# A change to a kernel

A Trainium2 kernel in raw Bass. Each change is traced through the code before it is run; then its result is given, and at the end why.

## The inputs

From the reference program:

~~~python
D_MODEL = 1024
BATCH = 1
SEQ = 512
DEPTH = 2
N_A = DEPTH // 2
N_B = DEPTH - N_A
HEAD_DIM = 64
MEM_LEN = 256
N_MEM_HEADS = 4
MEM_WIDTH = N_MEM_HEADS * HEAD_DIM
MIX_WIDTH = D_MODEL - MEM_WIDTH
CONV_CH = MIX_WIDTH
CONV_WIDTH = 31
N_FOX_HEADS = MIX_WIDTH // HEAD_DIM
D_FF = 2816
FFN_CONV_WIDTH = 3
BLOCK_Q = 128
RMS_EPS = 1e-6
LN_EPS = 1e-5
ROPE_THETA = 10000.0
N_SB_HEADS = D_MODEL // (2 * HEAD_DIM)
N_DSA_HEADS = D_MODEL // (2 * HEAD_DIM)
N_IDX_HEADS = 4
IDX_DIM = 64
DSA_TOPK_MAX = 256
N_DIFF_HEADS = D_MODEL // (2 * HEAD_DIM)
DIFF_DIM = HEAD_DIM
D_FF_2 = ((-(-8 * D_MODEL // 3)) + 255) // 256 * 256
SB_W = N_SB_HEADS * HEAD_DIM
DSA_W = N_DSA_HEADS * HEAD_DIM
EVEN_SPLITS = (SB_W, SB_W, SB_W, DSA_W, HEAD_DIM, HEAD_DIM, N_IDX_HEADS * IDX_DIM, IDX_DIM, N_IDX_HEADS)
EVEN_IN = sum(EVEN_SPLITS)
EVEN_OUT = SB_W + DSA_W
DIFF_W = N_DIFF_HEADS * 2 * DIFF_DIM
N_EVEN = (DEPTH + 1) // 2
N_ODD = DEPTH // 2
ALPHA = (2 * DEPTH) ** 0.25
def setup_inputs(seed=0):
    out = dict(first_inputs(seed))
    for name, value in second_inputs(seed + 1).items():
        if name != "x":
            out[name + "_2"] = value
    return out
def setup_inputs(seed=0):
    import zlib
    import numpy as np
    out = dict(_drawn_inputs(seed))
    spreads = {}
    factors = {'b_glu': 3.468,
     'ln_b': 3.742,
     'g_kv': 2.741,
     'g_mem': 8.0,
     'b_mod_2': 4.014,
     'lam_q1_2': 6.522,
     'lam_k1_2': 5.073,
     'lam_q2_2': 4.9,
     'lam_k2_2': 8.0,
     'subln_g_2': 22.841,
     'b_dw_f': 3.641}
    for name, (base, spread) in spreads.items():
        noise = np.random.default_rng([zlib.crc32(name.encode()), seed]).standard_normal(out[name].shape)
        drawn = base * np.exp(spread * noise) if base else spread * noise
        out[name] = jnp.asarray(drawn.astype(out[name].dtype))
    for name, factor in factors.items():
        out[name] = (out[name] * factor).astype(out[name].dtype)
    return out
~~~

## The kernel

This version passes the check below. Parts that the changes do not touch are left out, as marked.

~~~python
import itertools
import math
from contextlib import ExitStack
import concourse.bass as bass
from concourse import mybir
F32 = mybir.dt.float32
F32R = mybir.dt.float32r
B16 = mybir.dt.bfloat16
I32 = mybir.dt.int32
ACT = mybir.ActivationFunctionType
ALU = mybir.AluOpType
AX = mybir.AxisListType
P = 128
D = 1024
KD = D // P
# ... lines 16 to 18 left out
DH = 64
CONV = 768
NCONV = CONV // P
# ... lines 22 to 39 left out
SLOT = KD * STRIP
SLOTS = 3
DMA_SCRATCH = 2048
MOD_SLOTS = 2
MOD_STRIP = 1024
MOD_PARTS = 12
# ... lines 46 to 50 left out
def build(nc, a, out):
    ctx = ExitStack()
    with ctx:
# ... lines 54 to 56 left out
        raw = sb("raw", [P, 2, SLOT])
        wH = sb("wH", [P, SLOTS, SLOT], F32R)
# ... lines 59 to 65 left out
        before = sb("before", [P, P])
# ... lines 67 to 165 left out
            gate = sb("gate", [P, SEQ], F32, main)
# ... lines 167 to 200 left out
        def at(t, k, lo=0, hi=SEQ):
            return t[:, k, lo:hi] if isinstance(k, int) else t[:, bass.ds(k, 1), lo:hi].rearrange("p a n -> p (a n)")
        def span(t, lo, n):
            return t[:, :, lo:lo + n] if isinstance(lo, int) else t[:, :, bass.ds(lo, n)]
# ... lines 205 to 212 left out
                first = self.count
                self.count += n
                return first
        def sem(name):
            return ctx.enter_context(nc.semaphore(name))
# ... lines 218 to 224 stand in the diff
        mod_landed = [sem("mod_landed%d" % u) for u in range(MOD_SLOTS)]
        mod_free = [sem("mod_free%d" % u) for u in range(MOD_SLOTS)]
        out_written, affine_in = sem("out_written"), sem("affine_in")
        weights_high, weights_low = Signal("weights_high", "act"), Signal("weights_low", "dve")
        bank_read = [Signal("bank_read%d" % b, "pool") for b in range(RING)]
# ... lines 230 to 255 left out
        parts, lows = Signal("parts", "dve"), Signal("lows", "dve")
# ... lines 257 to 274 left out
                pass
        no_errands = NoErrands()
        class Strip:
            made = []
            landed = [0, 0]
            def __init__(self, form, kt, pieces, width, tokens, gain):
                self.n, self.slot, self.part = len(Strip.made), len(Strip.made) % 2, len(Strip.made) % SLOTS
                Strip.made.append(self)
                self.form, self.kt, self.pieces, self.width, self.tokens, self.gain = form, kt, pieces, width, tokens, gain
                Strip.landed[self.slot] += 16 * len(pieces)
                self.all_landed = Strip.landed[self.slot]
                wide = -(-tokens // (2 * P)) if form == "B" else -(-width // P)
                self.tiles = [Tile(self, f) for f in range(wide)]
                self.size = kt * width
# ... lines 289 to 296 stand in the diff
            def __init__(self, strip, f):
                self.strip, self.f = strip, f
                self.bank = next(Tile.ring)
                self.slot = len(Tile.made) % 4
                Tile.made.append(self)
                self.done = tile_done.reserve(1) + 1
                self.free = bank_read[self.bank].reserve(1)
                self.read = self.free + 1
            def groups(self):
                st = self.strip
                if st.form == "A":
                    def operands(wp, hp, k, lo=self.f * P):
                        return wp[:, st.part, k * st.width + lo:k * st.width + lo + P], hp[:, k, 0:st.tokens]
                    yield ps[:, self.bank, 0:st.tokens], operands
                else:
                    for j in range(2):
                        def operands(wp, hp, k, lo=(2 * self.f + j) * P):
                            return hp[:, k, lo:lo + P], wp[:, st.part, k * st.width:k * st.width + st.width]
                        yield ps[:, self.bank, j * st.width:j * st.width + st.width], operands
        def split_high(act, n):
            if n >= len(Strip.made):
                return
            st = Strip.made[n]
            act.wait_ge(raw_landed[st.slot], st.all_landed)
            if n >= SLOTS:
                act.wait_ge(tile_done.sem, Strip.made[n - SLOTS].tiles[-1].done)
            if st.gain is None:
                last = act.activation(wH[:, st.part, 0:st.size], raw[:, st.slot, 0:st.size], ACT.Copy)
            else:
                for k in range(st.kt):
# ... lines 327 to 343 stand in the diff
            st = Strip.made[n]
            dve.wait_ge(weights_high.sem, START + n + 1)
            if st.gain is None:
                last = dve.tensor_tensor(wL[:, st.part, 0:st.size], raw[:, st.slot, 0:st.size], wH[:, st.part, 0:st.size].bitcast(F32),
                                         ALU.subtract)
            else:
                for k in range(st.kt):
                    part = slice(k * st.width, k * st.width + st.width)
                    last = dve.scalar_tensor_tensor(wL[:, st.part, part], raw[:, st.slot, part], col(st.gain[0], st.gain[1] + k),
                                                    wH[:, st.part, part].bitcast(F32), ALU.mult, ALU.subtract)
            last.then_inc(weights_low.sem, 1)
        class Run:
            def __init__(self, form, count, kt, pieces, take, width=STRIP, tokens=SEQ, gain=None, order=None, lead=0):
                self.form, self.kt, self.take, self.lead = form, kt, take, lead
                self.strips = [Strip(form, kt, pieces(s), width, tokens, gain(s) if gain else None) for s in range(count)]
# ... lines 359 to 363 left out
            def tile_steps(self, pe, tile, srcH, srcL):
                n, last_group = tile.strip.n, None
                pe.wait_ge(bank_read[tile.bank].sem, tile.free)
                pe.wait_ge(weights_high.sem, START + n + 1)
                groups = list(tile.groups())
                for dst, operands in groups:
                    for t, (wp, hp) in enumerate(((wH, srcH), (wH, srcL), (wL, srcH))):
                        if t == 2:
                            pe.wait_ge(weights_low.sem, START + n + 1)
                        for k in range(self.kt):
                            left, right = operands(wp, hp, k)
                            last = pe.matmul(dst, left, right, start=(t == 0 and k == 0), stop=(t == 2 and k == self.kt - 1))
                        if t == 2 and dst is groups[-1][0]:
                            last.then_inc(tile_done.sem, 1)
                        yield
            def multiply_gated(self, pe, pair, srcH, srcL, gate):
                tiles = [t for st in pair for t in st.tiles]
                into = {t: next(t.groups()) for t in tiles}
                order = self.order or list(range(self.kt))
                together = self.kt - 2
                def high(tile, k):
                    dst, operands = into[tile]
                    pe.matmul(dst, *operands(wH, srcH, k), start=(k == order[0]), stop=False)
# ... lines 387 to 389 left out
                def low(tile, k):
                    dst, operands = into[tile]
                    return pe.matmul(dst, *operands(wH, srcL, k), start=False, stop=(k == order[-1]))
# ... lines 393 to 398 left out
                for some, i, new in rounds + [(tiles, i, True) for i in range(lead, together)]:
                    k = order[i]
                    if new:
                        gate.high(pe, k)
                    for tile in some:
# ... lines 404 to 416 stand in the diff
                    if i:
                        if new:
                            gate.low(pe, order[i - 1])
                        for tile in some:
                            low(tile, order[i - 1])
# ... lines 422 to 455 left out
        def columns(w, lo, n, k0=0, kt=KD):
            return span(w.rearrange("(k p) c -> p k c", p=P)[:, k0:k0 + kt, :], lo, n)
        def plain(w, lo=0, k0=0, kt=KD):
            return lambda s: [(0, STRIP, columns(w, s * STRIP + lo, STRIP, k0, kt))]
# ... lines 460 to 471 left out
        class Take:
# ... lines 473 to 477 left out
            def scalar(self, act):
                for s, st in self.numbered():
                    split_high(act, st.n + 2)
# ... lines 481 to 483 left out
            def vector(self, dve):
                for s, st in self.numbered():
                    split_low(dve, st.n + 2)
# ... lines 487 to 501 left out
        class TakeCopy(Take):
            def __init__(self, dst, scale=1.0):
                self.dst, self.scale = dst, scale
            def scalar_take(self, act, s, st):
                tile = st.tiles[0]
                act.wait_ge(tile_done.sem, tile.done)
                act.activation(self.dst[:, 2 * s, :], ps[:, tile.bank, :], ACT.Copy, scale=self.scale).then_inc(bank_read[tile.bank].sem, 1)
# ... lines 509 to 512 left out
        class TakeByScalar(Take):
            def __init__(self, dst, n=SEQ, first=0, scale=1.0):
                self.dst, self.n, self.first, self.scale = dst, n, first, scale
            def scalar_tile(self, act, tile):
                act.wait_ge(tile_done.sem, tile.done)
                act.activation(self.dst[:, self.first + tile.f, 0:self.n], ps[:, tile.bank, 0:self.n], ACT.Copy, scale=self.scale
# ... lines 519 to 526 left out
        class TakeValues(Take):
# ... lines 528 to 533 left out
            def scalar_tile(self, act, tile):
                if tile.f == 0:
                    to, values = self.halves(tile)
                    act.wait_ge(tile_done.sem, tile.done)
                    act.activation(to, values, ACT.Copy).then_inc(bank_read[tile.bank].sem, 1)
            def vector_tile(self, dve, tile):
                if tile.f == 1:
                    to, values = self.halves(tile)
                    dve.wait_ge(tile_done.sem, tile.done)
                    dve.tensor_copy(to, values).then_inc(bank_read[tile.bank].sem, 1)
        class TakeScaledValues(Take):
            def __init__(self, dst, root):
                self.dst, self.root = dst, root
            def scalar_tile(self, act, tile):
# ... lines 548 to 550 left out
                for j in range(2):
                    t = 2 * tile.f + j
                    last = act.activation(self.dst[:, t, s * w:s * w + w], ps[:, tile.bank, j * w:j * w + w], ACT.Copy,
                                          scale=rstd_col[:, t:t + 1])
                last.then_inc(bank_read[tile.bank].sem, 1)
        class TakeMemV(Take):
            def __init__(self, layer):
                self.layer = layer
            def scalar_tile(self, act, tile):
                act.wait_ge(tile_done.sem, tile.done)
                act.activation(memV[:, 2 * self.layer:2 * self.layer + 2, :], ps[:, tile.bank, 0:2 * MEM].rearrange("p (t c) -> p t c", t=2),
                               ACT.Copy).then_inc(bank_read[tile.bank].sem, 1)
        class TakeRope(Take):
# ... lines 564 to 580 left out
            def vector_tile(self, dve, tile):
                n, to = self.number(tile), self.dst(tile.strip.s, tile.f)
# ... lines 583 to 588 left out
                dve.tensor_tensor(to, to, tmpA[:, tile.slot, :], ALU.add).then_inc(rotated.sem, 1)
            def ready(self, pe, tile):
                pe.wait_ge(rotated.sem, self.turned0 + self.number(tile) + 1)
        class TakeSparse(TakeRope):
# ... lines 593 to 599 left out
            def scalar_tile(self, act, tile):
                if (tile.strip.s, tile.f) in self.ROPED:
                    super().scalar_tile(act, tile)
                else:
                    act.wait_ge(tile_done.sem, tile.done)
                    act.activation(angle[:, 0, :], ps[:, tile.bank, :], ACT.Copy).then_inc(bank_read[tile.bank].sem, 1)
# ... lines 606 to 609 left out
            def copy_keys(self, act):
# ... lines 611 to 614 left out
                act.activation(spK[DH:P, 0, :], spK[0:DH, 0, :], ACT.Copy).then_inc(sparse_keys.sem, 1)
            def keys_ready(self, pe):
                pe.wait_ge(sparse_keys.sem, self.keys0 + 1)
        class TakeResidual(Take):
# ... lines 619 to 628 left out
            def scalar_take(self, act, s, st):
# ... lines 630 to 635 left out
                for tile in st.tiles:
# ... lines 637 to 639 left out
                    act.activation(tmpA[:, tile.slot, :], x, ACT.Square).then_inc(squares.sem, 1)
# ... lines 641 to 687 left out
        class TakeLast(TakeResidual):
# ... lines 689 to 696 left out
            def scalar_take(self, act, s, st):
                if s == 1:
                    act.wait_ge(affine_in, 16 * 2 * QT)
                    act.activation(affine_high[:, :], affine_rows[:, :], ACT.Copy).then_inc(affine_split.sem, 1)
                if s == KD // 2 - 1:
                    fetch_root(act)
                for tile in st.tiles:
# ... lines 704 to 706 left out
                    act.activation(tmpA[:, tile.slot, :], x, ACT.Square).then_inc(squares.sem, 1)
                    if k < KD - 1:
                        act.activation(yT[:, k, :], x, ACT.Copy, scale=col(self.weight[0], self.weight[1] + k)).then_inc(weighted.sem, 1)
# ... lines 710 to 806 left out
        class TakeFF(Take):
# ... lines 808 to 821 left out
            def scalar(self, act):
# ... lines 823 to 825 left out
                for s in range(self.count + 1):
# ... lines 827 to 840 left out
                    if s:
                        act.wait_ge(ff_prod.sem, self.prod0 + s)
                        act.activation(gH[:, s - 1, :], ff_tmp[:, v, :], ACT.Copy).then_inc(ff_high.sem, 1)
# ... lines 844 to 880 left out
            def scalar_plain(self, act):
                for s, st in self.numbered():
# ... lines 883 to 887 left out
                    act.activation(gH[:, s, :], ff_tmp[:, s % 2, :], ACT.Copy).then_inc(ff_high.sem, 1)
# ... lines 889 to 914 left out
        def spread_quarters(pe, bank, src, row=0):
# ... lines 916 to 956 left out
        class NormParts(Parts):
# ... lines 958 to 995 left out
            def scalar(self, act):
                act.wait_ge(summed.sem, self.summed0 + 1)
                if self.bname:
                    act.activation(quarter_mean, ps[:, 6, 0:P], ACT.Copy).then_inc(means.sem, 1)
# ... lines 1000 to 1004 left out
                for k in range(KD):
                    act.wait_ge(parts.sem, self.part0 + k + 1)
# ... lines 1007 to 1028 left out
            def vector(self, dve):
# ... lines 1030 to 1051 left out
                for k in range(KD):
                    dve.scalar_tensor_tensor(xT[:, k, :], xT[:, k, :], col(self.gname, self.k0 + k), ps[:, 7, :],
                                             ALU.mult, ALU.mult).then_inc(parts.sem, 1)
# ... lines 1055 to 1154 left out
        class Mixed(Stage):
# ... lines 1156 to 1211 left out
            def logits(self, pe, t):
# ... lines 1213 to 1217 left out
                if not used:
                    for signal, count in self.first_use.get(bank, ()):
                        pe.wait_ge(signal.sem, count)
                if qt == 0:
                    pair.ready(pe)
                for hh in range(2):
                    lo = hh * DH
# ... lines 1225 to 1244 left out
            def value(self, pe, t):
# ... lines 1246 to 1249 left out
                if qt == 0:
                    used = [e for e in range(n) if self.outs[e] == self.outs[n]]
                    if not used:
                        for signal, count in self.first_use.get(self.outs[n], ()):
                            pe.wait_ge(signal.sem, count)
# ... lines 1255 to 1259 left out
                for k in range(blocks):
                    for hh in range(pair.heads):
                        lo, rows = (0, P) if pair.blend else (hh * DH, DH)
# ... lines 1263 to 1270 left out
            def tensor(self, pe):
                for signal, count in self.before:
                    pe.wait_ge(signal.sem, count)
                fill, units = self.filling(pe), len(self.units)
                for s in range(self.slots):
                    half = -(-self.steps[s] // 2)
                    logits_wait, turns_wait = self.busy.get(s, (0, 0))
                    if s in self.busy and self.norm:
                        signal, count = self.norm.free[1]
                        pe.wait_ge(signal.sem, count)
# ... lines 1281 to 1311 left out
            def scalar(self, act):
                units = len(self.units)
                for s in range(self.slots + 1):
# ... lines 1315 to 1320 left out
                    if s < units:
                        n, pair, qt = self.units[s]
                        seen, bank = self.seen(s), self.bank(s)
                        for hh in range(2):
                            c = self.mine(s) + hh
                            act.wait_ge(max_in.sem, self.max0 + 2 * s + hh + 1)
                            to = self.prob(s, hh)[:, 0:seen]
# ... lines 1328 to 1404 left out
            def take_scalar(self, act, n):
                act.wait_ge(value_in.sem, self.value0 + QT * n + QT)
                if self.norm is None:
                    act.activation(gH[:, self.pairs[n].out, :], self.out(n), ACT.Copy).then_inc(highs.sem, 1)
# ... lines 1409 to 1427 left out
        class HeadNorm:
# ... lines 1429 to 1443 left out
            def mean(self, pe, batch):
                if batch == 0:
                    for signal, count in self.free:
                        pe.wait_ge(signal.sem, count)
# ... lines 1448 to 1464 left out
            def take_scalar(self, act, n, product):
                act.activation(difQ[:, n, :], product, ACT.Copy).then_inc(heads_taken.sem, 1)
# ... lines 1467 to 1471 left out
            def high(self, act, n):
                act.wait_ge(normed.sem, self.normed0 + n + 1)
                act.activation(gH[:, n, :], difK[:, n, :], ACT.Copy).then_inc(highs.sem, 1)
# ... lines 1475 to 1530 left out
        class Tokens:
# ... lines 1532 to 1541 left out
            def scale(self, dve):
                for t, (src, to) in enumerate(self.tiles):
# ... lines 1544 to 1547 left out
                    dve.tensor_scalar(to, src, tok_inv[:, c:c + 1], None, ALU.mult).then_inc(normed.sem, 1)
        GAINS = 2 * KD
        class TokenGate:
# ... lines 1551 to 1572 left out
            def take_high(self, act, k):
                act.wait_ge(turned_heads.sem, self.turned0 + k + 1)
                act.activation(hH[:, k, :], ps[:, 6 + k % 2, :], ACT.Copy, scale=col("g_mix", k)).then_inc(highs.sem, 1)
            def take_low(self, dve, k):
                dve.wait_ge(highs.sem, self.high0 + k + 1)
                dve.scalar_tensor_tensor(hL[:, k, :], ps[:, 6 + k % 2, :], col("g_mix", k), hH[:, k, :].bitcast(F32), ALU.mult, ALU.subtract
                                         ).then_inc(lows.sem, 1)
        class RawTurn:
# ... lines 1581 to 1583 left out
            def steps(self, pe):
                for k in range(KD):
# ... lines 1586 to 1589 left out
                    yield
            def take(self, act, k):
                act.wait_ge(turned_heads.sem, self.turned0 + k + 1)
                act.activation(xT[:, k, :], ps[:, 6 + k % 2, :], ACT.Copy).then_inc(heads_taken.sem, 1)
        class MemTurn:
# ... lines 1595 to 1598 left out
            def steps(self, pe):
                pe.wait_ge(normed.sem, self.tokens.normed0 + 2)
                pe.wait_ge(heads_taken.sem, self.raw_turn.taken0 + KD)
                for i in range(KD // 2):
                    pe.wait_ge(lows.sem, self.low0 + i - 1)
                    for h in range(2):
                        for t, (src, to) in enumerate(self.tokens.tiles):
                            k = 2 * i + h
                            last = pe.transpose(ps[:, 6 + i % 2, (2 * h + t) * P:(2 * h + t) * P + P], to[:, k * P:k * P + P], ident[:, :])
                    last.then_inc(turned_heads.sem, 1)
                    yield
            def take_high(self, act, i):
                act.wait_ge(turned_heads.sem, self.turned0 + i + 1)
                for h in range(2):
                    last = act.activation(mH[:, 2 * i + h, :], ps[:, 6 + i % 2, h * MEM:h * MEM + MEM], ACT.Copy, scale=col("g_mem", 2 * i + h))
                last.then_inc(highs.sem, 1)
            def take_low(self, dve, i):
                dve.wait_ge(highs.sem, self.high0 + i + 1)
                for h in range(2):
                    k = 2 * i + h
                    last = dve.scalar_tensor_tensor(mL[:, k, :], ps[:, 6 + i % 2, h * MEM:h * MEM + MEM], col("g_mem", k),
                                                    mH[:, k, :].bitcast(F32), ALU.mult, ALU.subtract)
                last.then_inc(lows.sem, 1)
        class Modulation:
# ... lines 1623 to 1629 left out
            def load(self, pool, first, parts):
                for n in range(first * KD, (first + parts) * KD):
# ... lines 1632 to 1634 left out
                    layer, lo = p // (MOD_PARTS // 2), p % (MOD_PARTS // 2) * MOD_STRIP
                    pool.dma_start(mod_ring[:, u, :], a["w_mod_2"][layer][k * P:k * P + P, lo:lo + MOD_STRIP]).then_inc(mod_landed[u], 16)
# ... lines 1637 to 1657 left out
            def take_rows(self, act, p):
                act.wait_ge(mod_formed.sem, self.formed0 + 4 * p + 4)
                act.activation(mod_rows[:, :], ps[:, self.BANK, 0:self.GROUP_WIDTH], ACT.Copy).then_inc(mod_rowed.sem, 1)
# ... lines 1661 to 1665 left out
            def take_turned(self, act, p):
                act.wait_ge(mod_turned.sem, self.turned0 + p + 1)
                to = mod[:, KD * p:KD * p + KD].rearrange("p (g c) -> p c g", g=4)
                turned = ps[:, self.BANK, 0:self.GROUP_WIDTH].rearrange("p (c g q) -> p c g q", c=self.TURNS, q=GROUP)
                act.activation(to, turned[:, :, :, 0], ACT.Copy).then_inc(mod_taken.sem, 1)
# ... lines 1671 to 1678 left out
        class ModulationShare:
            UP, DOWN, SKIPPED = 2, 4, 2
            def __init__(self, modulation, first, parts):
                self.modulation, self.first, self.parts = modulation, first, parts
                self.adds, self.forms, self.turns, self.settles, self.biases = {}, {}, {}, {}, set()
            def plan(self, strips):
                p, k, nearest = self.first, 0, self.SKIPPED
                for i, st in enumerate(strips):
                    if i < nearest or p == self.first + self.parts:
# ... lines 1688 to 1695 left out
                assert p == self.first + self.parts
# ... lines 1697 to 1719 left out
        class Conv:
# ... lines 1721 to 1743 left out
            def make_diagonals(self, act, j, share):
                before = 2 * (j - self.BY_PE[0] - 1) + share + 1
                if before > 0:
                    act.wait_ge(taps_summed.sem, self.summed0 + before)
                for n in self.SHARES[share]:
                    last = act.activation(self.diagonal(n), ident[:, :], ACT.Copy, scale=self.weight(j, n))
# ... lines 1750 to 1756 stand in the diff
                    if i >= 2:
                        pe.wait_ge(conv_begun.sem, self.begun0 + j - 1)
                    for share, taps in enumerate(self.SHARES):
                        pe.wait_ge(diag_made.sem, self.made0 + 2 * i + share + 1)
                        for n in taps:
# ... lines 1762 to 1765 left out
                            if n % 2 or n == self.PE_TAPS - 1:
                                yield
            def begin(self, act, j, glu):
# ... lines 1769 to 1771 left out
                else:
                    act.wait_ge(glu_done.sem, glu.glu0 + j + 1)
                    act.activation(conv_y[:, j, :], conv_v[:, j, :], ACT.Identity, bias=col("b_dw_a", j), scale=self.weight(j, 0)
                                   ).then_inc(conv_begun.sem, 1)
            def rounds(self, dve):
                begun = 0
                for round in self.plan:
# ... lines 1779 to 1782 left out
                    for j, back in round:
                        to = conv_y[:, j, back:SEQ]
                        dve.scalar_tensor_tensor(to, conv_v[:, j, 0:SEQ - back], self.weight(j, back), to, ALU.mult, ALU.add)
# ... lines 1786 to 1790 left out
                    yield
        class ConvNorm(Parts):
            WIDTH = 1.0 / CONV
            SUMS = 6
            def __init__(self, conv):
# ... lines 1796 to 1798 left out
                self.root0, self.part0 = roots.reserve(1), parts.reserve(NCONV)
                self.mean0, self.spread0, self.inverted0 = means.reserve(1), spread_out.reserve(2), inverted.reserve(1)
                self.plain0 = plains.reserve(NCONV)
            def add_quarters(self, pe, lo, src, first, final):
                for g in range(QT):
                    last = pe.matmul(ps[GROUP * g:GROUP * g + GROUP, self.SUMS, lo:lo + P], ones[:, 0:GROUP], src[:, g * P:g * P + P],
                                     start=first and lo == 0, stop=final, skip_group_check=True)
# ... lines 1806 to 1825 left out
            def scalar_means(self, act):
                act.wait_ge(summed.sem, self.summed0 + NCONV)
                act.activation(quarter_square, ps[:, self.SUMS, 0:P], ACT.Square, scale=self.WIDTH).then_inc(squares.sem, 1)
                act.activation(quarter_mean, ps[:, self.SUMS, 0:P], ACT.Copy, scale=self.WIDTH).then_inc(means.sem, 1)
            def scalar(self, act):
                act.wait_ge(inverted.sem, self.inverted0 + 1)
                act.activation(quarter_inv, quarter_std, ACT.Sqrt).then_inc(roots.sem, 1)
                for k in range(NCONV):
                    act.wait_ge(parts.sem, self.part0 + k + 1)
# ... lines 1835 to 1852 left out
            def vector(self, dve):
# ... lines 1854 to 1858 left out
                for k in range(NCONV):
                    dve.scalar_tensor_tensor(conv_y[:, k, :], conv_y[:, k, :], col("ln_g", k), ps[:, 1, :], ALU.mult, ALU.mult
                                             ).then_inc(parts.sem, 1)
# ... lines 1862 to 1885 left out
        class Opening(Stage):
# ... lines 1887 to 1890 left out
            def __init__(self, glu, q_mem, mem):
                super().__init__()
                self.glu, self.q_mem, self.mem = glu, q_mem, mem
# ... lines 1894 to 1900 left out
            def gain_turned(self, pe):
                pe.wait_ge(gain_in, 16)
                pe.transpose(ps[:, 4, 0:GAINS], vec_rows[0:GAINS, 0, :], ident[0:GAINS, 0:GAINS]).then_inc(vectors_turned, 1)
            def columns_turned(self, pe):
                pe.wait_ge(columns_taken, 1)
                pe.wait_ge(first_vectors_in, 16 * (len(first_vector_loads) - 1))
                pe.wait_ge(vectors_in, 16 * len(vector_loads))
                for j in range(VT):
                    last = pe.transpose(ps[:, 4 + j // 4, j % 4 * P:j % 4 * P + P], vec_rows[:, j, :], ident[:, :])
# ... lines 1910 to 1915 stand in the diff
                pe.wait_ge(constants_in, 1)
                keep_busy(pe, 0, 11)
                self.gain_turned(pe)
                keep_busy(pe, 0, 6)
                self.gate.between = self.columns_turned
                self.glu.multiply_gated(pe, self.glu.strips[:1], hH, hL, self.gate)
                side = self.side(pe)
                pe.wait_ge(columns_taken, 2)
                for run, strips in ((self.glu, self.glu.strips[1:]), (self.q_mem, self.q_mem.strips)):
# ... lines 1925 to 1929 left out
                    for tile in run.strips[0].tiles:
                        for _ in run.tile_steps(pe, tile, mH, mL):
                            next(side, None)
            def scalar(self, act):
                fetch_root(act)
                self.x_tokens.statistics(act, tmpA[:, 0:2, :].rearrange("p a n -> p (a n)"))
# ... lines 1936 to 1950 stand in the diff
                act.drain().then_inc(columns_taken, 1)
                self.mem_tokens.statistics(act, tmpA[:, 2:4, :].rearrange("p a n -> p (a n)"))
                act.activation(silu_c[:, :], cols[:, row_of["c"]:row_of["c"] + KD], ACT.Silu)
                for s, st in enumerate(self.glu.strips):
                    split_high(act, st.n + 2)
                    self.glu.take.scalar_take(act, s, st)
# ... lines 1957 to 1962 left out
                    if s - 1 in self.conv.BY_PE:
                        self.conv.begin(act, s - 1, self.glu.take)
                    if s not in self.conv.BY_PE:
                        self.conv.begin(act, s, self.glu.take)
# ... lines 1967 to 1969 left out
                    if s == 1:
                        self.raw_turn.take(act, 6)
                        self.raw_turn.take(act, 7)
                        for i in range(KD // 2):
                            self.mem_turn.take_high(act, i)
                st = self.q_mem.strips[0]
                split_high(act, st.n + 2)
                self.q_mem.take.scalar_take(act, 0, st)
                for n, run in enumerate(self.mem):
                    st = run.strips[0]
                    split_high(act, st.n + 2)
                    if n == 0:
                        self.conv.begin(act, NCONV - 1, self.glu.take)
# ... lines 1983 to 1985 left out
                    next(self.rounds, None)
            def vector(self, dve):
                self.rounds = self.conv.rounds(dve)
                dve.wait_ge(constants_in, 1)
                dve.tensor_copy(ident16[:, :], ident[:, :])
# ... lines 1991 to 2006 stand in the diff
                    self.glu.take.vector_take(dve, s, st)
                    split_low(dve, st.n + 2)
                    if s == 1:
                        for i in range(KD // 2):
                            self.mem_turn.take_low(dve, i)
                            if i < KD // 2 - 1:
                                self.convolve(dve, self.ROUNDS["turn"])
                    self.convolve(dve, self.ROUNDS[s])
                split_low(dve, self.q_mem.strips[0].n + 2)
                self.convolve(dve, self.ROUNDS[6])
                for run, rounds in zip(self.mem, self.MEM_ROUNDS):
                    split_low(dve, run.strips[0].n + 2)
# ... lines 2019 to 2045 left out
        class Angles:
            def __init__(self):
                self.ready0, self.made0 = angles_in.reserve(1), tables_made.reserve(1)
            def turn_back(self, dve, n, quarter, part):
                to, turns = angle[:, n, :], angle[:, 3, :]
                if part == 0:
# ... lines 2052 to 2057 left out
                else:
                    dve.scalar_tensor_tensor(to, turns, -TWO_PI_HIGH, angle[:, 0, :], ALU.mult, ALU.add)
                    dve.drain()
                    dve.scalar_tensor_tensor(to, turns, -TWO_PI_LOW, to, ALU.mult, ALU.add)
                    dve.drain()
                    dve.tensor_scalar(to, to, quarter * 2.0 * math.pi, math.pi * (1 - 2.0 ** -22), ALU.add, ALU.min)
                    dve.drain()
                    dve.tensor_scalar(to, to, -math.pi * (1 - 2.0 ** -22), None, ALU.max)
# ... lines 2066 to 2098 left out
        class Choose:
# ... lines 2100 to 2109 left out
            def tensor(self, pe, st):
# ... lines 2111 to 2119 left out
                for n in self.scored_in.get(i, ()):
# ... lines 2121 to 2124 left out
                    lo, seen = h % 2 * DH, (qt + 1) * P
                    pe.matmul(ps[:, 6 + n % 2, 0:seen], ixQ[lo:lo + DH, h // 2, qt * P:qt * P + P], spK[lo:lo + DH, 1, 0:seen],
                              start=True, stop=True).then_inc(index_in.sem, 1)
            def scalar(self, act, st):
# ... lines 2129 to 2131 left out
                if i == 2:
                    act.wait_ge(values_turned.sem, self.turn0 + 1)
                    turned = ps[:, 7, :].rearrange("p (t c) -> p t c", t=QT)
                    act.activation(spV[:, :, 0:DH], turned[:, :, 0:DH], ACT.Copy)
                    act.activation(spV[:, :, DH:DH + IDX], turned[:, :, P - IDX:P], ACT.Copy, scale=IDX ** -0.5)
# ... lines 2137 to 2143 left out
            def vector(self, dve, st):
# ... lines 2145 to 2148 left out
                for n in self.scored_in.get(i, ()):
# ... lines 2150 to 2152 left out
                    weight, to = spV[:, qt, DH + h:DH + h + 1], chosen[:, qt, 0:seen]
                    if h == 0:
                        dve.tensor_scalar(to, angle[:, n % 4, 0:seen], weight, None, ALU.mult).then_inc(scored.sem, 1)
                    else:
                        dve.scalar_tensor_tensor(to, angle[:, n % 4, 0:seen], weight, to, ALU.mult, ALU.add).then_inc(scored.sem, 1)
# ... lines 2158 to 2183 left out
        class Stick(Stage):
# ... lines 2185 to 2203 left out
            def logits(self, pe, i):
# ... lines 2205 to 2207 left out
                for k, f in self.FIRST.items():
# ... lines 2209 to 2214 left out
                    for h in range(2):
                        lo = h * DH
# ... lines 2217 to 2237 left out
            def values(self, pe, i):
# ... lines 2239 to 2244 left out
                for k in range(QT):
# ... lines 2246 to 2248 left out
                    for h in range(2):
                        lo = i * P + h * DH
# ... lines 2251 to 2261 left out
            def take_high(self, act, i):
                act.wait_ge(stick_pv.sem, self.pv0 + i + 1)
                act.activation(gH[:, i, :], ps[:, self.bank(i), :], ACT.Copy).then_inc(highs.sem, 1)
            def scalar(self, act):
                fetch_table(act, ACT.Softplus)
                for i in range(self.PAIRS):
# ... lines 2268 to 2273 left out
                    for h in range(2):
                        for part, (lo, hi) in enumerate(((0, SEQ), (SEQ, 1280))):
                            act.wait_ge(stick_sum.sem, self.sum0 + 4 * i + 2 * h + part + 1)
                            act.activation(stick_w[:, h, lo:hi], self.z(h)[:, lo:hi], ACT.Exp).then_inc(stick_wt.sem, 1)
# ... lines 2278 to 2289 left out
            def take_low(self, dve, i):
                dve.wait_ge(highs.sem, self.gate.high0 + i + 1)
                dve.tensor_tensor(gL[:, i, :], ps[:, self.bank(i), :], gH[:, i, :].bitcast(F32), ALU.subtract).then_inc(lows.sem, 1)
# ... lines 2293 to 2302 left out
        class Output(Stage):
# ... lines 2304 to 2315 left out
            def load(self, pool, mixed):
# ... lines 2317 to 2319 left out
                for t in range(QT):
                    for lo, name in ((GROUP * t, "ln_ffn_g_2"), (GROUP * t + 3, "ln_ffn_b_2")):
                        pool.dma_start(affine_rows[lo:lo + 3, :], a[name][1].partition_broadcast(3)).then_inc(affine_in, 16)
# ... lines 2323 to 2335 left out
            def tensor(self, pe):
# ... lines 2337 to 2346 left out
                sum_quarters(pe, self.STATS, mean_of, tmpA[:, self.last_tile.slot, :], False, True).then_inc(summed.sem, 1)
# ... lines 2348 to 2364 left out
            def scalar(self, act):
                act.wait_ge(summed.sem, self.summed0 + 1)
                act.activation(quarter_square, ps[:, self.MEANS, 0:P], ACT.Square).then_inc(squares.sem, 1)
                act.activation(quarter_mean, ps[:, self.MEANS, 0:P], ACT.Copy, scale=row_marks[:, 0:1]).then_inc(means.sem, 1)
# ... lines 2369 to 2410 left out
        glu = Run("A", NCONV, KD, pairs_of(w, 0, w, CONV), TakeGlu())
# ... lines 2412 to 2565 left out
        def _(sp):
            for t in range(QT):
                sp.dma_start(tok_x[:, t, :], a["x"][0][t * P:t * P + P, :]).then_inc(x_in[t], 16)
            to, src = first_vector_loads[0]
            sp.dma_start(to, src).then_inc(gain_in, 16)
            loads[0].load(sp)
            for to, src in first_vector_loads[1:]:
                sp.dma_start(to, src).then_inc(first_vectors_in, 16)
            sp.wait_ge(raw_landed[0], loads[0].all_landed)
# ... lines 2575 to 2581 left out
        def _(pool):
# ... lines 2583 to 2604 left out
            for to, src in vector_loads:
                pool.dma_start(to, src).then_inc(vectors_in, 16)
# ... lines 2607 to 2669 left out
~~~

## The check

Each version is built for the chip and then run in the instruction-level simulator with its race detector on. The run must end, and the outputs must be finite and agree with the reference within bounds. A version can fail by a data race, a semaphore race, a deadlock, NaN or inf, wrong values, a read of memory that it has not written, or a refusal by the build. The simulator fills memory that was never written with NaN and refuses most reads of bytes that still belong to an earlier tile.

## Change 1, to the kernel above

~~~diff
--- before.py
+++ after.py
@@ -218,7 +218,7 @@
         tensor_done, scalar_done, vector_done = sem("tensor_done"), sem("scalar_done"), sem("vector_done")
         eps_in = sem("eps_in")
         constants_in, vectors_in, first_vectors_in, tables_in = sem("constants_in"), sem("vectors_in"), sem("first_vectors_in"), sem("tables_in")
-        gain_in, first_high, first_low = sem("gain_in"), sem("first_high"), sem("first_low")
+        gain_in, half_high, half_low, first_half_in = sem("gain_in"), sem("half_high"), sem("half_low"), sem("first_half_in")
         x_in, mem_in = [sem("x_in%d" % t) for t in range(QT)], [sem("mem_in%d" % t) for t in range(2)]
         vectors_turned, columns_taken = sem("vectors_turned"), sem("columns_taken")
         raw_landed = [sem("raw_landed0"), sem("raw_landed1")]
@@ -289,8 +289,12 @@
             def load(self, queue):
                 to = raw[:, self.slot, 0:self.size].rearrange("p (k c) -> p k c", k=self.kt)
                 queue.wait_ge(weights_low.sem, START + self.n - 1)
-                for lo, hi, src in self.pieces:
-                    queue.dma_start(to[:, :, lo:hi], src).then_inc(raw_landed[self.slot], 16)
+                parts = [(0, self.kt, raw_landed[self.slot])]
+                if self.n == 0:
+                    parts = [(0, self.kt // 2, first_half_in), (self.kt // 2, self.kt, raw_landed[self.slot])]
+                for k0, k1, landed in parts:
+                    for lo, hi, src in self.pieces:
+                        queue.dma_start(to[:, k0:k1, lo:hi], src[:, k0:k1, :]).then_inc(landed, 16)
         class Tile:
             made = []
             ring = itertools.cycle(range(RING))
@@ -327,17 +331,21 @@
                     part = slice(k * st.width, k * st.width + st.width)
                     last = act.activation(wH[:, st.part, part], raw[:, st.slot, part], ACT.Copy, scale=col(st.gain[0], st.gain[1] + k))
             last.then_inc(weights_high.sem, 1)
-        def split_high_part(act, st, part, signal):
+        def split_high_part(act, st, part):
             half = slice(part * st.size // 2, (part + 1) * st.size // 2)
-            act.wait_ge(raw_landed[st.slot], st.all_landed)
-            act.activation(wH[:, st.part, half], raw[:, st.slot, half], ACT.Copy).then_inc(signal, 1)
-        def split_low_part(dve, st, part, signal):
+            if st.n == 0 and part == 0:
+                act.wait_ge(first_half_in, 16 * len(st.pieces))
+            else:
+                act.wait_ge(raw_landed[st.slot], st.all_landed)
+            act.activation(wH[:, st.part, half], raw[:, st.slot, half], ACT.Copy).then_inc(weights_high.sem if part else half_high, 1)
+        def split_low_part(dve, st, part):
             half = slice(part * st.size // 2, (part + 1) * st.size // 2)
-            dve.wait_ge(first_high, 1)
             if part:
                 dve.wait_ge(weights_high.sem, START + st.n + 1)
+            else:
+                dve.wait_ge(half_high, st.n + 1)
             dve.tensor_tensor(wL[:, st.part, half], raw[:, st.slot, half], wH[:, st.part, half].bitcast(F32), ALU.subtract
-                              ).then_inc(signal, 1)
+                              ).then_inc(weights_low.sem if part else half_low, 1)
         def split_low(dve, n):
             if n >= len(Strip.made):
                 return
@@ -404,13 +412,13 @@
                         if i == 0:
                             pe.wait_ge(bank_read[tile.bank].sem, tile.free)
                         if i == 0 and tile.strip.n == 0:
-                            pe.wait_ge(first_high, 1)
+                            pe.wait_ge(half_high, 1)
                         if i == (0 if tile.strip.n else self.kt // 2):
                             pe.wait_ge(weights_high.sem, START + tile.strip.n + 1)
                         high(tile, k)
                     for tile in some:
                         if i == 0 and tile.strip.n == 0:
-                            pe.wait_ge(first_low, 1)
+                            pe.wait_ge(half_low, 1)
                         if i == (0 if tile.strip.n else self.kt // 2):
                             pe.wait_ge(weights_low.sem, START + tile.strip.n + 1)
                         weight_low(tile, k)
@@ -1750,7 +1758,6 @@
                 last.then_inc(diag_made.sem, 1)
             def taps(self, pe, mem_turn, glu):
                 yield
-                yield
                 pe.wait_ge(lows.sem, mem_turn.low0 + KD // 2)
                 for i, j in enumerate(self.BY_PE):
                     pe.wait_ge(glu_done.sem, glu.glu0 + j + 1)
@@ -1910,6 +1917,7 @@
                 last.then_inc(vectors_turned, 1)
             def side(self, pe):
                 yield from self.raw_turn.steps(pe)
+                yield
                 yield from self.mem_turn.steps(pe)
                 yield from self.conv.taps(pe, self.mem_turn, self.glu.take)
             def tensor(self, pe):
@@ -1936,15 +1944,14 @@
                 act.wait_ge(vectors_turned, 1)
                 act.activation(cols[:, 0:GAINS], ps[:, 4, 0:GAINS], ACT.Copy)
                 act.drain().then_inc(columns_taken, 1)
-                split_high_part(act, self.glu.strips[0], 0, first_high)
+                split_high_part(act, self.glu.strips[0], 0)
                 self.gate.take_high(act, 0)
                 self.gate.take_high(act, 1)
-                split_high_part(act, self.glu.strips[0], 1, weights_high.sem)
-                self.gate.take_high(act, 2)
-                self.gate.take_high(act, 3)
-                split_high(act, 1)
-                for k in range(4, KD):
+                split_high_part(act, self.glu.strips[0], 1)
+                for k in range(2, KD):
                     self.gate.take_high(act, k)
+                    if k in (4, 5):
+                        split_high_part(act, self.glu.strips[1], k - 4)
                 act.wait_ge(vectors_turned, 2)
                 act.activation(cols[:, GAINS:4 * P], ps[:, 4, GAINS:4 * P], ACT.Copy)
                 act.activation(cols[:, 4 * P:VT * P], ps[:, 5, 0:(VT - 4) * P], ACT.Copy)
@@ -1991,16 +1998,15 @@
                 dve.tensor_copy(causal16[:, :], causal[:, :])
                 dve.tensor_copy(before16[:, :], before[:, :])
                 self.x_tokens.scale(dve)
-                split_low_part(dve, self.glu.strips[0], 0, first_low)
+                split_low_part(dve, self.glu.strips[0], 0)
                 dve.wait_ge(columns_taken, 1)
                 self.gate.take_low(dve, 0)
                 self.gate.take_low(dve, 1)
-                split_low_part(dve, self.glu.strips[0], 1, weights_low.sem)
-                self.gate.take_low(dve, 2)
-                self.gate.take_low(dve, 3)
-                split_low(dve, 1)
-                for k in range(4, KD):
+                split_low_part(dve, self.glu.strips[0], 1)
+                for k in range(2, KD):
                     self.gate.take_low(dve, k)
+                    if k in (4, 5):
+                        split_low_part(dve, self.glu.strips[1], k - 4)
                 self.mem_tokens.scale(dve)
                 dve.wait_ge(columns_taken, 2)
                 for s, st in enumerate(self.glu.strips):
~~~

### Trace

1. Hunks in order.
 - Semaphores `first_high`, `first_low` become `half_high`, `half_low`, and `first_half_in` is added.
 - `Strip.load` splits strip 0 by k into 0..kt/2, signalling `first_half_in`, and kt/2..kt, signalling `raw_landed[0]`. Other strips get one part with extra slicing.
 - `split_high_part` and `split_low_part` choose their own waits and signals, over `raw`, `wH`, `wL`.
 - `multiply_gated` uses the new names.
 - `taps` loses one `yield`, and `side` gains one between the raw and the memory turns.
 - The ACT opening splits strip 1 in halves after `take_high(4)` and `take_high(5)`. The DVE opening mirrors that.

2. Counts of the strip 0 load. The glu pieces come from `pairs_of(w, 0, w, CONV)`. Its body is left out; say it gives m pieces. `Strip.landed` adds 16·m, so `all_landed` is 16·m. The second half raises `raw_landed[0]` by exactly 16·m and the first half raises `first_half_in` by 16·m. ACT waits `16 * len(st.pieces)`. With m = 2 both totals are 32, so only the full count satisfies either wait. Strip 2, also in slot 0, has `all_landed` 64, and the increments are 32 + 32. The totals agree.

3. Do the half slices match the k cut? `raw` is viewed as `(k c)` with kt = 8, so k 0..3 is elements 0..size/2. That is exactly `slice(part * st.size // 2, ...)` for part 0. Part 1 reads k 4..7 and waits `raw_landed[0] >= all_landed`, raised only by those k. No half reads bytes whose DMA it did not wait for.

4. Shape of `src[:, k0:k1, :]`. `columns` returns a span over `p k c`, three-dimensional. For later strips the slice is 0:kt on both sides, so shapes are unchanged. Some piece builders are left out, but each source feeds the three-dimensional `to[:, :, lo:hi]`. A two-dimensional one is not shown.

5. Is the first half ordered against reuse of slot 0? Strip 2's load waits `weights_low >= START + 1`. That comes from DVE's part 1 of strip 0, issued after part 0, which waited `half_high >= 1`. ACT raised that after waiting for `first_half_in`. VectorE is a strict FIFO by the Trainium skill's page on PSUM, and part 0's read belongs to the earlier instruction. ACT's read of half 1 ends before `weights_high`, which DVE's part 1 waits for. Both the write and all reads of slot 0 therefore precede the new DMA.

6. SP waits `raw_landed[0] >= all_landed` after issuing. That no longer counts the first half, which raises `first_half_in` instead. What SP does next is left out. Reads of the first half go through ACT's own `first_half_in` wait, so the printed consumers do not lean on SP's wait. Strip 1 goes to slot 1, other bytes.

7. The removed `dve.wait_ge(first_high, 1)`. DVE part 0 of strip n now waits `half_high >= n + 1`, 1 for strip 0 and 2 for strip 1. ACT increments once per part 0: first strip 0, then strip 1. Part 1 waits `weights_high >= START + n + 1`, raised by ACT's part 1. All increments of `half_high` are from one in-order engine. PE's `half_high >= 1` can thus be met first only by strip 0. `half_low` is raised to 1 and 2 by DVE alone, and PE waits 1.

8. Could PE read an unfilled half? In `multiply_gated`, glu has no order, so i equals k. At i = 0 PE waits `half_high` and `half_low`, and reads k 0..3 until i = 4. There it waits `weights_high` and `weights_low` at START + 1. Lagged `low` uses `order[i - 1]`, already covered. Strip 1 goes through `tile_steps`, which waits START + 2 on each. Those now come from the part 1 instructions, which follow part 0 on their engines. Every k is covered.

9. Does strip 1 write a wH part in use? Its part index is 1 % 3 = 1, first use, so no `tile_done` wait is due. `split_high` itself waits only from n >= 3. The later loop begins at `st.n + 2` = 2, so strip 1 is split exactly once; `weights_high` goes START+1, START+2, START+3 in order.

10. Opening order, as a cycle hunt. ACT: s0p0, high 0, 1, s0p1, high 2, 3, 4, s1p0, high 5, s1p1, high 6, 7. DVE: s0p0, low 0, 1, s0p1, low 2, 3, 4, s1p0, low 5, s1p1, low 6, 7. Each DVE item waits on the same ACT item. PE's k = 4 needs strip 0's part 1, issued before `take_high(2)` on both engines. s1p0 waits `raw_landed[1]`, whose load waits `weights_low >= START + 0`, needing no strip low. Nothing points backward, and `take_high(4)` has only moved ahead of strip 1.

11. The side generator. Raw turn is taken as one yield per k, from its printed final `yield` in the loop. Old calls: 1..8 raw, 9..12 memory, 13 and 14 empty, 15 the `lows` wait. New calls: 1..8 raw, 9 empty, 10..13 memory, 14 empty, 15 the `lows` wait. Taps keep their place; memory turns move one call later.

12. Can that shift hang? The calling lines 1925-1929 are left out; with one call per `tile_steps` yield, a strip gives 2 tiles × 3 = 6 calls. Strip 1 covers 1..6, strip 2 covers 7..12, and call 13 falls after the first t of strip 3. Formerly the last memory turn was inside strip 2. ACT at s == 1 sits in `take_high(3)` for that turn. To get there PE needs strip 3's high weights and a free bank for tile 6. `split_high(act, st.n + 2)` at s = 1 splits strip 3 before those takes. Its load waits `weights_low >= START + 2`, strip 1's low, already done; its `tile_done` wait is on strip 0.

13. The bank for tile 6: RING's value is left out. With 4 banks, tile 6 reuses tile 2's bank, a strip 1 tile. `scalar_take` and `vector_take` for s = 1 stand before the memory takes. With any ring above 2 the previous user of that bank is in strip 1 or earlier. The low weights of strip 3 are needed only at t = 2, after call 13, and `split_low(3)` also precedes `take_low`. The first candidate cycle does not close.

14. Memory turn 3 waits `low0 + 2`, the lows of turns 0 and 1. Those need highs from turns already issued at calls 10 and 11. The convolve rounds between lows depend on begins made earlier; their waits are left out. Call 15 waits all four lows, which need only call 13. Banks 6 and 7 are still guarded by the `heads_taken` wait at `taken0 + KD`, then by these lows.

15. Legality: ACT copies SBUF to SBUF, DVE subtracts two SBUF tensors at partition start 0, DMAs are plain copies with an uncast destination. Results are elementwise the same as with whole strips.

16. Weighing. No fault appears on any printed line. The riskiest new access is the read of strip 0's first half, closed by `act.wait_ge(first_half_in, 16 * len(st.pieces))`. The next is the later memory turn, closed by strip 3's split standing before the takes. What remains is the unprinted call pattern and ring size. The forecast is a pass.

Verdict before the run: it passes the check (chance of passing: 88 in 100).

### Result

The version passed the check. It also gave the right result on a Trainium2 chip.

## Why change 1 passed

A near version failed with a semaphore race:

~~~text
SemaphoreRace: Activation (I-14456) waits for semaphore $119 raw_landed0 >= 32, which can be met by SP (I-58) (incremented it to 16), SP (I-59) (incremented it to 32) and also by SP (I-60) (incremented it to 48), SP (I-61) (incremented it to 64): on hardware the wait may pass after either.
~~~

From that version to this one:

~~~diff
--- before.py
+++ after.py
@@ -219,5 +219,5 @@
         eps_in = sem("eps_in")
         constants_in, vectors_in, first_vectors_in, tables_in = sem("constants_in"), sem("vectors_in"), sem("first_vectors_in"), sem("tables_in")
-        gain_in, half_high, half_low = sem("gain_in"), sem("half_high"), sem("half_low")
+        gain_in, half_high, half_low, first_half_in = sem("gain_in"), sem("half_high"), sem("half_low"), sem("first_half_in")
         x_in, mem_in = [sem("x_in%d" % t) for t in range(QT)], [sem("mem_in%d" % t) for t in range(2)]
         vectors_turned, columns_taken = sem("vectors_turned"), sem("columns_taken")
@@ -282,6 +282,5 @@
                 Strip.made.append(self)
                 self.form, self.kt, self.pieces, self.width, self.tokens, self.gain = form, kt, pieces, width, tokens, gain
-                self.shares = 1 if self.n else 2
-                Strip.landed[self.slot] += 16 * len(pieces) * self.shares
+                Strip.landed[self.slot] += 16 * len(pieces)
                 self.all_landed = Strip.landed[self.slot]
                 wide = -(-tokens // (2 * P)) if form == "B" else -(-width // P)
@@ -291,8 +290,10 @@
                 to = raw[:, self.slot, 0:self.size].rearrange("p (k c) -> p k c", k=self.kt)
                 queue.wait_ge(weights_low.sem, START + self.n - 1)
-                some = self.kt // self.shares
-                for k in range(0, self.kt, some):
+                parts = [(0, self.kt, raw_landed[self.slot])]
+                if self.n == 0:
+                    parts = [(0, self.kt // 2, first_half_in), (self.kt // 2, self.kt, raw_landed[self.slot])]
+                for k0, k1, landed in parts:
                     for lo, hi, src in self.pieces:
-                        queue.dma_start(to[:, k:k + some, lo:hi], src[:, k:k + some, :]).then_inc(raw_landed[self.slot], 16)
+                        queue.dma_start(to[:, k0:k1, lo:hi], src[:, k0:k1, :]).then_inc(landed, 16)
         class Tile:
             made = []
@@ -333,5 +334,8 @@
         def split_high_part(act, st, part):
             half = slice(part * st.size // 2, (part + 1) * st.size // 2)
-            act.wait_ge(raw_landed[st.slot], st.all_landed // 2 if part < st.shares - 1 else st.all_landed)
+            if st.n == 0 and part == 0:
+                act.wait_ge(first_half_in, 16 * len(st.pieces))
+            else:
+                act.wait_ge(raw_landed[st.slot], st.all_landed)
             act.activation(wH[:, st.part, half], raw[:, st.slot, half], ACT.Copy).then_inc(weights_high.sem if part else half_high, 1)
         def split_low_part(dve, st, part):
~~~

The place most likely to break was ACT's wait for the first half of strip 0. SP issues four DMAs for that strip, two per half, before any consumer answers. In the near version all four raised `raw_landed[self.slot]`, and `split_high_part` waited for `st.all_landed // 2`, which is 32 of 64. The message names exactly this: I-58 and I-59 can bring `raw_landed0` to 32, but I-60 and I-61 can raise it too, so 32 does not identify the first half.

The DMA skill page gives the rule: completion is not FIFO per issuing engine, and DMAs in flight sharing a semaphore can fill each other's count. The message enforces the same rule.

Here the first pair has its own semaphore, through `parts = [(0, self.kt // 2, first_half_in), (self.kt // 2, self.kt, raw_landed[self.slot])]`. ACT waits `16 * len(st.pieces)`, 32, which is the semaphore's full total. The second pair alone brings `raw_landed[0]` to `all_landed`, also 32, and strip 2 cannot add to it before `weights_low` reaches START + 1. The older kernel was protected because both its part waits used `st.all_landed`, the whole strip's count. The near version was not run on the chip as far as the text shows.

The trace in hindsight. Step 2 decided the case: each wait needs every increment of its own semaphore that is ordered neither after the wait nor after the increments that it counts. Step 5 closed the reuse of slot 0. Recounted with m = 2, as the four SP increments of the message support: 32 and 32 for strip 0, `all_landed` 64 for strip 2. Steps 11 to 13 rested on left-out lines: the raw turn's body, the calls of `next(side, None)`, two tiles per strip and the value of RING. Step 4 assumed three-dimensional piece sources, and step 6 left SP's next lines open. The pass shows that this build accepts those shapes and that the moved `yield` does not deadlock; it does not confirm the guessed call positions.

To carry over. When a load is split so that a consumer can start on its first part, check that each increment of the semaphore that a wait does not count is ordered after the wait or after the increments that it counts; a partial count shared with later DMAs ordered after neither does not show which bytes landed.
